# A change to a kernel

A Trainium2 kernel in Tile. Each change is traced through the code before it is run; then its result is given, and at the end why.

## The inputs

From the reference program:

~~~python
D_MODEL = 1024
BATCH = 1
SEQ = 512
DEPTH = 2
N_EVEN = (DEPTH + 1) // 2
N_ODD = DEPTH // 2
EPS = 1e-6
S5_WIDTH = D_MODEL // 2
S5_GROUP = 16
S5_GROUPS = S5_WIDTH // S5_GROUP
S5_STATE = 64
DT_MIN = 1e-3
DT_MAX = 1e-1
SWA_HEADS = 8
SWA_HEAD_DIM = 64
SWA_WIDTH = SWA_HEADS * SWA_HEAD_DIM
DILATED_CONFIGS = ((128, 1), (512, 4), (2048, 16))
SWA_BLOCK = 128
ROPE_THETA = 10000.0
EVEN_IN = S5_WIDTH + 3 * SWA_WIDTH
EVEN_MIX = S5_WIDTH + SWA_WIDTH
MLSTM_HEADS = 8
MLSTM_HEAD_DIM = D_MODEL // MLSTM_HEADS
MLSTM_WIDTH = MLSTM_HEADS * MLSTM_HEAD_DIM
MLSTM_CHUNK = 64
CONV_WIDTH = 4
ODD_IN = 4 * MLSTM_WIDTH + 2 * MLSTM_HEADS
MLP_HIDDEN = 4 * D_MODEL
kernel_name = 'hybrid_s5_dilated_swa_mlstm_trunk'
~~~

The reference program's inputs, by name, type and shape:

~~~text
x: float32 [1, 512, 1024]
norm_mix_g: float32 [2, 1024]
norm_mlp_g: float32 [2, 1024]
mlp_w1: float32 [2, 1024, 4096]
mlp_w2: float32 [2, 4096, 1024]
ev_w_in: float32 [1, 1024, 2048]
s5_a_re: float32 [1, 32, 64]
s5_a_im: float32 [1, 32, 64]
s5_log_dt: float32 [1, 32]
s5_b_re: float32 [1, 32, 64, 16]
s5_b_im: float32 [1, 32, 64, 16]
s5_c_re: float32 [1, 32, 16, 64]
s5_c_im: float32 [1, 32, 16, 64]
s5_d: float32 [1, 512]
s5_w_glu: float32 [1, 512, 512]
swa_q_g: float32 [1, 64]
swa_k_g: float32 [1, 64]
ev_w_out: float32 [1, 1024, 1024]
od_w_in: float32 [1, 1024, 4112]
od_b_gates: float32 [1, 16]
od_conv_w: float32 [1, 4, 2048]
od_conv_b: float32 [1, 2048]
od_head_g: float32 [1, 1024]
od_w_out: float32 [1, 1024, 1024]
~~~

## The kernel

This version passes the check below. Parts that the changes do not touch are left out, as marked.

~~~python
import math
from contextlib import ExitStack
import numpy as np
import concourse.bass as bass
import concourse.tile as tile
from concourse import mybir
from concourse._compat import with_exitstack
F32 = mybir.dt.float32
F32R = mybir.dt.float32r
I32 = mybir.dt.int32
AF = mybir.ActivationFunctionType
ALU = mybir.AluOpType
AX = mybir.AxisListType
P = 128
T = 512
D = 1024
KT = D // P
EPS = 1e-6
NEG = -1e30
MAGIC = 12582912.0
RSQ = float(0x5F3759DF)
ODD_SEQ = ("z0 v0 N0 g0 v1 v2 v3 q0 c0 k0 q1 s0 k1 n0 q2 s1 k2 n1 o0 h0 q3 s2 k3 n2 o1 h1 q4 s3 k4 n3 "
           "v4 v5 v6 v7 o2 h2 q5 s4 k5 n4 o3 h3 q6 s5 k6 n5 o4 h4 q7 s6 k7 n6 o5 h5 o6 s7 h6 n7 o7 h7")
EVEN_SEQ = ("u0 C0 a0 K0 E0 b0 u1 n0 T0 a2 C1 u2 E1 v0 v1 K1 C2 u3 E2 v2 B0 B1 v3 O0 K2 T1 b2 n2 a1 r0 C3 B2 r2 E3 a3 b1 B3 O1 K3 b3 "
            "h0 n3 h1 G0 n1 h2 h3 T2 h4 X h5 h6 h7 T3 G1 r1 h8 h9 h10 h11 h12 r3 O2 h13 h14 h15 h16 h17 h18 O3 h19 h20 h21 h22 h23 h24 h25 h26 h27 h28 "
            "h29 G2 G3 h30 h31 h32 Y h33 h34 ")
OUT_ORDER = (0, 4, 6, 3, 2, 5, 1, 7)
EXTRA = {"PN": list(range(8)), "QADD": [False, True], "SQL": [False, True], "PPOW": [False, True], "TS": [True]}
class Slab:
    def __init__(self, tiles):
        self.tiles = tiles
        self.pos = [0] * len(tiles)
    def mark(self):
        return list(self.pos)
    def reset(self, m):
        self.pos = list(m)
    def get(self, shape, dt=None):
        n = int(np.prod(shape[1:]))
        for i, t in enumerate(self.tiles):
            if self.pos[i] + n <= T:
                ap = t[:, self.pos[i]:self.pos[i] + n]
                self.pos[i] += n
                if dt is not None:
                    ap = ap.bitcast(dt)
                if len(shape) == 3:
                    ap = ap.rearrange("p (a b) -> p a b", b=shape[2])
                return ap
        raise ValueError("slab")
class Trunk:
    def __init__(self, ctx, tc, a, out, dbg=None, stop=None):
        self.ctx, self.tc, self.nc = ctx, tc, tc.nc
        self.a, self.out, self.dbg, self.stop = a, out, dbg or {}, stop
        self.n = 0
        self.cp = ctx.enter_context(tc.tile_pool(name="cp", bufs=1))
        self.wp = ctx.enter_context(tc.tile_pool(name="wp", bufs=3))
        self.tp = ctx.enter_context(tc.tile_pool(name="tp", bufs=2))
        self.ps = ctx.enter_context(tc.tile_pool(name="ps", bufs=2, space=bass.MemoryType.PSUM))
    def t(self, pool, shape, tag, dt=F32, bufs=None):
        self.n += 1
        kw = {} if bufs is None else {"bufs": bufs}
        return pool.tile(list(shape), dt, tag=tag, name=f"{tag}_{self.n}", **kw)
    def c(self, shape, name, dt=F32):
        return self.t(self.cp, shape, name, dt, 1)
    def tmp(self, tag, shape=(P, T), dt=F32, bufs=2):
        return self.t(self.tp, shape, tag, dt, bufs)
    def skip(self, pool, n):
        self.nc.gpsimd.memset(self.t(pool, (P, n // 4), "skip", F32, 1), 0.0)
    def acc(self):
        return self.t(self.ps, (P, T), "acc", F32, 4)
    def psa(self, shape=(P, T)):
        return self.t(self.ps, shape, "psa", F32, 2)
    def psb(self, shape=(P, T)):
        return self.t(self.ps, shape, "psb", F32, 2)
    def tt(self, o, x, y, op):
        return self.nc.vector.tensor_tensor(out=o, in0=x, in1=y, op=op)
    def mul(self, o, x, y):
        return self.tt(o, x, y, ALU.mult)
    def add(self, o, x, y):
        return self.tt(o, x, y, ALU.add)
    def sub(self, o, x, y):
        return self.tt(o, x, y, ALU.subtract)
    def stt(self, o, x, s, y, op0, op1):
        return self.nc.vector.scalar_tensor_tensor(out=o, in0=x, scalar=s, in1=y, op0=op0, op1=op1)
    def ts(self, o, x, s1, op0, s2=None, op1=None):
        if s2 is None:
            return self.nc.vector.tensor_scalar(out=o, in0=x, scalar1=s1, scalar2=None, op0=op0)
        return self.nc.vector.tensor_scalar(out=o, in0=x, scalar1=s1, scalar2=s2, op0=op0, op1=op1)
    def act(self, o, x, f, bias=0.0, scale=1.0, accum=None):
        kw = {} if accum is None else {"accum_out": accum}
        return self.nc.scalar.activation(o, x, f, bias=bias, scale=scale, **kw)
    def copy_act(self, o, x):
        return self.nc.scalar.activation(o, x, AF.Copy)
    def mm(self, o, l, r, start, stop):
        return self.nc.tensor.matmul(o, l, r, start=start, stop=stop)
    def dma(self, o, i):
        return self.nc.sync.dma_start(out=o, in_=i)
    def dump(self, name, ap):
        if name in self.dbg:
            self.nc.sync.dma_start(out=self.dbg[name], in_=ap)
    AHEAD_DMA = 3
    AHEAD_SPLIT = 2
    RAW_BUFS = 3
    MORE_DMA = 1
    def w_init(self, units):
        self.wp2 = None
        self.units, self.wi, self.wd, self.wsx = units, 0, 0, 0
        self.raw, self.split = {}, {}
    def w_dma(self, n):
        while self.wd < n:
            r = self.t(self.wp, (P, 1024), "wr", F32, self.RAW_BUFS)
            u = self.units[self.wd]
            self.dma(r, u() if callable(u) else u)
            self.raw[self.wd] = r
            self.wd += 1
# ... lines 115 to 127 left out
    def w_next(self):
        self.w_pump()
        u = self.split.pop(self.wi)
        self.wi += 1
        self.w_pump()
        return u
    def mm3(self, acc, wh, wl, ah, al, first, last):
        self.mm(acc, wh, ah, first, False)
        self.mm(acc, wh, al, False, False)
        self.mm(acc, wl, ah, False, last)
    def proj(self, acts, acc=None, first=True, last=True, ks=range(KT), order=None):
        acc = acc if acc is not None else self.acc()
        h, l = self.w_next()
        ks = list(ks)
        order = list(order if order is not None else range(len(ks)))
        for n, i in enumerate(order):
            s = slice(i * P, (i + 1) * P)
            ah, al = acts[ks[i]]
            self.mm3(acc, h[:, s], l[:, s], ah, al, first and n == 0, last and n == len(ks) - 1)
        return acc
    def prep(self, k, gi, sq=True):
        g = self.gain[:, gi, k:k + 1]
        x = self.x[k]
        if k == 0:
            self.hgs = self.t(self.hp, (P, 16, T), "hg", F32R, 1)
        hi, lo = self.hgs[:, k], self.hgs[:, 8 + k]
        self.act(hi, x, AF.Identity, scale=g)
        self.stt(lo, x, g, hi.bitcast(F32), ALU.mult, ALU.subtract)
        self.hg[k] = (hi, lo)
        if sq:
            self.sumsq(k, gi)
    def sumsq(self, k, gi):
        x = self.x[k]
        if gi == 0 and self.SSPE:
            sq = self.tmp("ev", bufs=3)
            self.act(sq, x, AF.Square)
            if k == 0:
                self.ssp = self.psb()
            for b in range(4):
                self.mm(self.ssp[:, b:b + 1], sq[:, b * P:(b + 1) * P], self.onec, k == 0 and b == 0, k == KT - 1 and b == 3)
        elif k == 0:
            self.ss = self.tmp("ss", bufs=1)
            self.act(self.ss, x, AF.Square)
        else:
            sq = self.tmp("ev", bufs=3)
            self.act(sq, x, AF.Square)
            self.add(self.ss, self.ss, sq)
    def rsqrt(self, v, pool, tag):
# ... lines 176 to 182 left out
        for _ in range(3):
# ... lines 184 to 187 left out
    def spread(self, col):
        p = self.psb()
        for b in range(4):
            self.mm(p[:, b * P:(b + 1) * P], col[:, b:b + 1].to_broadcast([P, P]), self.ident, True, True)
        r = self.tmp("r", bufs=1)
        self.copy_act(r, p)
        return r
    def norm_cols(self):
        p, self.ssp = getattr(self, 'ssp', None), None
        if p is None:
            p = self.psb()
            for b in range(4):
                self.mm(p[:, b:b + 1], self.ss[:, b * P:(b + 1) * P], self.onec, True, True)
        self.vc = self.tmp("vc", (P, 4), bufs=1)
        self.ts(self.vc, p[:, 0:4], EPS, ALU.add)
    def norm_finish(self):
        self.norm_cols()
        self.rc = self.rsqrt(self.vc, self.tp, "rc")
        self.r = self.spread(self.rc)
    def norm_finish_sq(self):
        self.norm_cols()
        rc2 = self.tmp("rc2", (P, 4), bufs=1)
        self.nc.vector.reciprocal(out=rc2, in_=self.vc)
        return self.spread(rc2)
    def mlp(self, nxt):
        with self.tc.tile_pool(name="mp", bufs=1) as mp:
            for half in range(2):
                s = []
                for m in range(16):
                    z = self.proj(self.hg)
                    if half == 0 and m == 1:
                        r2 = self.norm_finish_sq()
                    rr = self.tmp("rr")
                    self.act(rr, z, AF.Relu)
                    sh = self.t(mp, (P, T), f"sh{m}", F32R)
                    sl = self.t(mp, (P, T), f"sl{m}", F32R)
                    self.act(sh, rr, AF.Square)
                    sf = self.tmp("sf")
                    self.mul(sf, rr, z)
                    self.sub(sl, sf, sh.bitcast(F32))
                    s.append((sh, sl))
                for m in range(KT):
                    o = self.proj(s, first=True, last=False, ks=range(0, 8))
                    self.proj(s, acc=o, first=False, last=True, ks=range(8, 16))
                    e = self.tmp("ev", bufs=3)
                    self.mul(e, o, r2)
                    self.add(self.x[m], self.x[m], e)
                    if half == 1:
                        self.prep(m, nxt)
    TS_AT = (2, 5, 8, 11, 14, 17, 20, 23)
    def t_sums(self, mp, u):
        q = [self.t(mp, (P, 1024), f"tq{n}", bufs=1) for n in range(4)]
        for n in range(4):
            self.dma(q[n], self.a["w2s"][n, u])
        b11, b12, b21, b22 = q
        self.sub(b11, b12, b11)
        self.sub(b12, b22, b12)
        self.sub(b22, b22, b11)
        self.sub(b21, b22, b21)
        for n, r in ((1, b11), (3, b12), (2, b22), (4, b21)):
            d = self.t(self.dp, (P, 1024), f"T{n}_{u}", bufs=1)
            self.dma(d, r)
            self.tq[n, u] = d
    def x_rows(self, i):
        n, t = i // 4, i % 4
        p = self.psb()
        for k in range(4):
            self.nc.tensor.transpose(p[:, k * P:(k + 1) * P], self.x[4 * n + k][:, t * P:(t + 1) * P], self.ident)
        if n == 0:
            r = self.tmp(("ss", "r", "sf", "sf")[t], bufs=(1, 1, 2, 2)[t])
        else:
            r = self.xt(t)
        self.copy_act(r, p)
        self.xr[t, n] = r
    def s_raw(self, i, k):
        first, second = slice(0, 256), slice(256, 512)
        lo, hi = self.sq[k], self.sq[16 + k]
        return {1: lo[:, first], 2: hi[:, first], 3: hi[:, first], 4: hi[:, second],
                5: lo[:, second], 6: hi[:, second], 7: lo[:, first]}[i]
    def prod_unit(self, mp, i, u, accs):
        h, l = self.w_next()
        for k2 in range(2):
            k = 2 * u + k2
            raw = self.s_raw(i, k)
            sp = self.t(mp, (P, 2, 256), "sp", F32R, 5)
            sh, sl = sp[:, 0], sp[:, 1]
            self.copy_act(sh, raw)
            self.sub(sl, raw, sh.bitcast(F32))
            a, b, c, d = self.s_raw(1, k), self.s_raw(5, k), self.s_raw(2, k), self.s_raw(4, k)
            if i == 1:
                self.sub(a, a, b)
                self.add(b, b, d)
            elif i == 4:
                self.sub(d, d, a)
            elif i == 2:
                self.sub(c, c, d)
            s = slice(k2 * T, (k2 + 1) * T)
            for m in range(2):
                ms = slice(m * P, (m + 1) * P)
                self.mm(accs[m], sh[:, ms], h[:, s], k == 0, False)
                self.mm(accs[m], sh[:, ms], l[:, s], False, False)
                self.mm(accs[m], sl[:, ms], h[:, s], False, k == 15)
    def prod_out(self, i, accs):
        def up(t, n, y, c):
            x = self.xr[t, n]
            self.stt(x, y, c[:, t:t + 1], x, ALU.mult, ALU.add)
            if i in self.DONE[t // 2, n]:
                self.dma(self.out[2 * t + n], x)
        for m in range(2):
            y = accs[m]
            if i == 1:
                e = self.pe[m] = self.tmp(("rA", "rB")[m], bufs=1)
                self.copy_act(e, y)
                up(m, 0, y, self.rc2)
            elif i == 4:
                up(2 + m, 0, y, self.nrc2)
            elif i == 6:
                self.add(self.pe[m], self.pe[m], y)
            elif i == 7:
                v = self.pv[m] = self.tmp(("qs", "qv")[m], bufs=1)
                self.add(v, self.pe[m], y)
                up(2 + m, 0, v, self.rc2)
            elif i == 5:
                self.add(self.pv[m], self.pv[m], y)
                self.add(self.pe[m], self.pe[m], y)
                up(2 + m, 1, self.pv[m], self.rc2)
                up(m, 1, self.pe[m], self.rc2)
            else:
                up(m, 0 if i == 2 else 1, y, self.rc2)
    PRODS = (1, 4, 6, 7, 5, 2, 3)
    DONE = {(0, 0): (2,), (0, 1): (3,), (1, 0): (7,), (1, 1): (5,)}
    def mlp_rows(self):
        self.tq, self.xr, self.pe, self.pv = {}, {}, {}, {}
        with self.tc.tile_pool(name="mp", bufs=1) as mp:
            self.sq = []
            p1 = None
            for m in range(32):
                z = self.proj(self.hg)
                if m == 1:
                    self.norm_cols()
                    rc2 = self.tmp("rc2", (P, 8), bufs=1)
                    self.rc2, self.nrc2 = rc2[:, 0:4], rc2[:, 4:8]
                    self.nc.vector.reciprocal(out=self.rc2, in_=self.vc)
                    self.ts(self.nrc2, self.rc2, -1.0, ALU.mult)
                rr = self.tmp("rr")
                self.act(rr, z, AF.Relu)
                s = self.t(mp, (P, T), f"s{m}")
                self.act(s, rr, AF.Square)
                self.sq.append(s)
                if 2 <= m < 10:
                    self.x_rows(m - 2)
                if m in self.TS_AT:
                    self.t_sums(mp, self.TS_AT.index(m))
                if m > 16 and m % 2:
                    p1 = p1 or [self.psa(), self.psa()]
                    self.prod_unit(mp, 1, (m - 17) // 2, p1)
            self.prod_out(1, p1)
            for i in self.PRODS[1:]:
                accs = [self.acc(), self.acc()]
                for u in range(8):
                    self.prod_unit(mp, i, u, accs)
                self.prod_out(i, accs)
    def rows_units(self):
        a = self.a
        un = []
        for m in range(32):
            un.append(a["w1"][1, m])
            if m > 16 and m % 2:
                un.append(a["w2s"][0, (m - 17) // 2])
        src = {4: 4, 6: 2, 7: 3, 5: 1, 2: None, 3: None}
        for i in self.PRODS[1:]:
            q = src[i]
            for u in range(8):
                if i == 2:
                    un.append(a["w2s"][2, u])
                elif i == 3:
                    un.append(a["w2s"][3, u])
                else:
                    un.append(lambda q=q, u=u: self.tq[q, u])
        return un
    def out_proj(self, acts, gi, order=range(KT)):
        for m in range(KT):
            o = self.proj(acts, order=order)
            self.add(self.x[m], self.x[m], o)
            self.prep(m, gi)
    def exp_acc(self, pool, y, z):
        n = list(z.shape)
        mk = pool.mark()
        k, f, i = pool.get(n), pool.get(n), pool.get(n, I32)
        self.ts(k, z, 1.4426950408889634, ALU.mult, MAGIC, ALU.add)
        self.ts(k, k, MAGIC, ALU.subtract, 127.0, ALU.min)
# ... lines 379 to 391 left out
    def sincos(self, pool, sn, cs, th):
        n = list(th.shape)
        mk = pool.mark()
        k, r, r2, ps, pc, q, aa, bb, e = [pool.get(n) for _ in range(9)]
        self.ts(k, th, 0.6366197723675814, ALU.mult, MAGIC, ALU.add)
        self.ts(k, k, MAGIC, ALU.subtract)
        self.stt(r, k, -1.5703125, th, ALU.mult, ALU.add)
        self.stt(r, k, -4.83751296997070312e-4, r, ALU.mult, ALU.add)
        self.stt(r, k, -7.54978994154e-8, r, ALU.mult, ALU.add)
        self.mul(r2, r, r)
        self.ts(ps, r2, -1.9515295891e-4, ALU.mult, 8.3321608736e-3, ALU.add)
        self.mul(ps, ps, r2)
        self.stt(ps, ps, -1.6666654611e-1, r2, ALU.add, ALU.mult)
        self.mul(ps, ps, r)
        self.add(ps, ps, r)
        self.ts(pc, r2, 2.443315711809948e-5, ALU.mult, -1.388731625493765e-3, ALU.add)
        self.mul(pc, pc, r2)
        self.stt(pc, pc, 4.166664568298827e-2, r2, ALU.add, ALU.mult)
        self.stt(pc, pc, -0.5, r2, ALU.add, ALU.mult)
        self.ts(pc, pc, 1.0, ALU.add)
        self.ts(q, k, 0.25, ALU.mult, MAGIC, ALU.add)
# ... lines 413 to 416 left out
        self.ts(bb, aa, 4.0, ALU.is_equal)
        self.sub(e, e, bb)
        self.ts(bb, aa, 1.0, ALU.is_equal)
        self.mul(bb, bb, q)
        self.mul(aa, pc, e)
        self.mul(cs, ps, bb)
        self.sub(cs, aa, cs)
        self.mul(aa, ps, e)
        self.mul(sn, pc, bb)
        self.add(sn, aa, sn)
        pool.reset(mk)
    def s5_params(self, pool):
        G = 32
        u = lambda name, shape=(P, G): self.t(pool, shape, "s5_" + name)
        lp = Slab([self.tmp("rA", bufs=1), self.tmp("rB", bufs=1), self.tmp("qs", bufs=1)])
        prm = self.prm
        are, aim, ldt = prm[:, 0], prm[:, 1], prm[:, 2]
        w = lambda name, shape=(P, G): lp.get(shape)
        dt = w("dt")
        self.exp_acc(lp, dt, ldt)
# ... lines 437 to 532 left out
    def ypair(self, k):
        return self.t(self.zp, (P, 2, T), f"y{k}", F32R)
    def xt(self, k):
        return self.t(self.cp, (P, T), f"x{k}", F32, 1)
    def s5_rot(self, pool, Q):
        nc = self.nc
        gs = slice(8 * Q, 8 * Q + 8)
        v3 = lambda t: t.rearrange("p (g k) -> p g k", k=64)
        A, S = v3(self.xt(6)), v3(self.xt(7))
# ... lines 542 to 557 left out
        E = self.t(pool, (P, 2, 8, 64), "E", bufs=2)
# ... lines 559 to 563 left out
    def powers(self, pool, Q, o, x1, x2, lr, li, cuts):
        gs = slice(8 * Q, 8 * Q + 8)
        for lo, hi in zip(cuts, cuts[1:]):
            n = hi - lo
            v = lambda l: l[:, lo:hi, gs].rearrange("p i g -> p g i").unsqueeze(3).to_broadcast([P, 8, n, 16])
            xv = lambda x: x.unsqueeze(2).to_broadcast([P, 8, n, 16])
            w = self.t(pool, (P, 8, 4, 16), "w1")
            self.mul(o[:, :, lo:hi], xv(x1), v(lr))
            self.mul(w[:, :, 0:n], xv(x2), v(li))
            self.add(o[:, :, lo:hi], o[:, :, lo:hi], w[:, :, 0:n])
    def s5_pow_b(self, pool, Q):
        B = self.t(pool, (P, 4, 8, 16), "bin", bufs=2)
        self.dma(B, self.a["s5_bc"][Q])
        Z = self.t(pool, (P, 8, 8, 16), "Z")
        self.powers(pool, Q, Z, B[:, 0], B[:, 1], self.lrr, self.lsr, (0, 4, 7))
        self.copy_act(Z[:, :, 7], B[:, 0])
        BT = self.t(pool, (P, 8, P), "BT")
# ... lines 581 to 587 left out
    def s5_pow_c(self, pool, Q):
        B = self.s5b[Q]
        dd = self.t(pool, (P, 2, 16), "dd")
        CG = self.t(pool, (P, 8, 9, 16), "CG", bufs=2)
        self.mul(dd, self.s5d[:, Q].unsqueeze(2).to_broadcast([P, 2, 16]), self.eye.unsqueeze(1).to_broadcast([P, 2, 16]))
        self.powers(pool, Q, CG, B[:, 2], B[:, 3], self.la, self.lb, (0, 3, 6, 9))
        self.s5z[Q] = (CG, dd)
    def s5_mats(self, pool, Q):
        CG, dd = self.s5z.pop(Q)
        b1 = self.s5b.pop(Q).rearrange("p n g c -> p (n g c)")
        KS = self.ypair(Q % 2 + 2).bitcast(F32)[:, 0, 0:2 * P]
        KS3 = KS.rearrange("p (h s) -> p h s", s=P)
        DT = self.DT[Q % 2]
# ... lines 601 to 613 left out
    def s5_lift(self, pool, Q):
        U = self.t(pool, (P, 8, 64), "U", bufs=4)
        d = self.t(self.dp, (8, 16, 8, 64), "dl", bufs=4)
        self.dma(d.rearrange("j c g k -> (c g) j k"), self.ul[Q])
        self.dma(U.rearrange("p g k -> p (g k)"), d.rearrange("j c g k -> (j c) (g k)"))
        self.s5u[Q] = U
    def s5_in(self, pool, Q):
        gs = slice(8 * Q, 8 * Q + 8)
        BT = self.s5bt.pop(Q)
# ... lines 623 to 625 left out
        E = self.s5e.pop(Q)
        U = self.s5u[Q]
# ... lines 628 to 632 left out
        w1 = self.t(pool, (P, T), "wi")
        w2 = self.xt(3)
# ... lines 635 to 639 left out
        W = self.t(pool, (P, T), "W", bufs=2)
        self.nc.vector.tensor_tensor_scan(out=W, data0=rho.rearrange("p g k -> p (g k)"), data1=w1, initial=0.0, op0=ALU.mult, op1=ALU.add)
        x1 = self.t(pool, (P, T), "wi")
# ... lines 643 to 647 left out
        X = self.t(pool, (P, 8, 64), "W", bufs=2)
# ... lines 649 to 653 left out
    def s5_out(self, pool, Q):
        CG, DT = self.s5c.pop(Q)
        U, X = self.s5u.pop(Q), self.s5x.pop(Q)
# ... lines 657 to 661 left out
        Y = self.xt(Q)
# ... lines 663 to 669 left out
    def s5_gelu(self, zp, Q):
        yl = self.s5yl.pop(Q)
        self.act(yl, yl, AF.Gelu_apprx_tanh)
        y = self.ypair(Q)
        gh, gl = y[:, 0], y[:, 1]
        self.copy_act(gh, yl)
        self.sub(gl, yl, gh.bitcast(F32))
        self.yg[Q] = (yl, gh, gl)
    def s5_glu(self, zp):
        acts = [(self.yg[k][1], self.yg[k][2]) for k in range(4)]
        accs = []
# ... lines 681 to 688 left out
        for m in range(4):
# ... lines 690 to 698 left out
            self.mix[m] = (yh, yl)
    def qk_unit(self, i, isk, half, tag, bufs):
        z = self.proj(self.hg)
        s = self.tmp(tag, bufs=bufs)
        self.act(s, z, AF.Square)
        c = (self.kp if isk else self.qp)[2 * i + half]
        self.copy_act(c, z)
        return c, s
    def qk_a(self, i, isk):
        self.qk[i, isk] = [self.qk_unit(i, isk, 0, "ev", 3)]
    def qk_b(self, i, isk):
        (A, sa), (B, sb) = self.qk[i, isk][0], self.qk_unit(i, isk, 1, "rr", 2)
        if self.QADD:
            self.add(sa, sa, sb)
        self.qk[i, isk] = [A, B, (sa,) if self.QADD else (sa, sb)]
# ... lines 714 to 729 left out
    def qk_rot(self, i, isk):
        A, B, _, ye = self.qk.pop((i, isk))
# ... lines 732 to 736 left out
        cc = self.tmp("qv", bufs=1)
# ... lines 738 to 752 left out
        for half, r in ((0, rA), (64, rB)):
            dst = self.kp if isk else self.qp
            for hp in range(2):
                self.dma(dst[2 * i + hp][half:half + 64], r[64 * hp:64 * hp + 64])
    def v_unit(self, acts, accs, u):
        h, l = self.w_next()
        for k2 in range(2):
            k = 2 * u + k2
            ah, al = acts[k]
            s = slice(k2 * T, (k2 + 1) * T)
            for b in range(4):
                bs = slice(b * P, (b + 1) * P)
                self.mm(accs[b], ah[:, bs], h[:, s], k == 0, False)
                self.mm(accs[b], ah[:, bs], l[:, s], False, False)
                self.mm(accs[b], al[:, bs], h[:, s], False, k == KT - 1)
    LAG = 2
    PPOW = True
    TS = True
    SQL = False
    QADD = False
    PN = 5
    EVD = [1]
    SSPE = False
    DTQ = "gpsimd"
    def hgt(self, i):
        return self.ats[:, i]
    def att_init(self):
        self.at_steps = [(h, b) for h in range(8) for b in range(4)]
        self.at_p, self.at_qm, self.at_t, self.at_n = {}, {}, {}, 0
        self.ats = self.t(self.hp, (P, 16, T), "hg", F32, 1)
        m = [self.hgt(13), self.hgt(14), self.hgt(15)]
        self.dma(m[0][:, 0:384], self.a["amask"][:, 0:384])
        self.dma(m[1][:, 0:384], self.a["amask"][:, 384:768])
        self.dma(m[2], self.a["amask"][:, 768:1280])
        self.at_mask = [m[0][:, 0:P], m[0][:, P:3 * P], m[1][:, 0:3 * P], m[2]]
# ... lines 788 to 809 left out
    def att_trans(self, h, b):
        at = self.at_t[h] = self.ats[:, 4 * (h % 2):4 * (h % 2) + 4]
        t = self.psb()
        p = self.at_p.pop((h, b))
        for k in range(b + 1):
            self.nc.tensor.transpose(t[:, k * P:(k + 1) * P], p[:, k * P:(k + 1) * P], self.ident)
        dst, src = at[:, 0:b + 1, b * P:(b + 1) * P], t[:, 0:(b + 1) * P].rearrange("p (k q) -> p k q", q=P)
        if b in self.EVD:
            self.nc.vector.tensor_copy(out=dst, in_=src)
        else:
            self.copy_act(dst, src)
    def att_pv(self, h):
# ... lines 822 to 827 left out
        R = self.psb()
# ... lines 829 to 839 left out
    def att_step(self, i):
        if i == 0:
            self.att_init()
        n = len(self.at_steps)
        if i < n:
            self.att_scores(*self.at_steps[i])
        j = i - self.LAG - 1
        if 0 <= j < n and self.at_steps[j][1] == 3 and self.at_steps[j][0] % 2:
            self.att_pv(self.at_steps[j][0])
        if 0 <= i - self.LAG < n:
            self.att_trans(*self.at_steps[i - self.LAG])
    def even(self):
        nc = self.nc
        self.mix, self.qk = {}, {}
        self.s5b, self.s5bt = {}, {}
        self.s5c, self.s5u, self.s5x, self.s5yl, self.s5e, self.s5z, self.yg, self.ul = {}, {}, {}, {}, {}, {}, {}, {}
        with ExitStack() as es:
            zp = self.zp = es.enter_context(self.tc.tile_pool(name="zp", bufs=1))
            qp = es.enter_context(self.tc.tile_pool(name="qkv", bufs=1))
            self.qp = [self.t(qp, (P, T), f"q{h}") for h in range(4)]
            self.kp = [self.t(qp, (P, T), f"k{h}") for h in range(4)]
            s5s = ExitStack()
            sp = s5s.enter_context(self.tc.tile_pool(name="s5", bufs=1))
            self.DT = [self.t(sp, (P, 8, P), f"DT{i}") for i in range(2)]
            for d in self.DT:
                nc.gpsimd.memset(d, 0.0)
            for k in range(KT):
                if k == self.PN:
                    self.s5_params(sp)
                self.prep(k, 0, not self.SQL)
            if self.SQL:
                for k in range(KT):
                    self.sumsq(k, 0)
            def u_proj(m):
                z = self.proj(self.hg)
                if m == 0:
                    self.norm_finish()
                ul = self.xt(4 + m % 2).rearrange("p (j k) -> p j k", j=8)
                self.mul(ul, z.rearrange("p (k j) -> p j k", j=8), self.r.rearrange("p (k j) -> p j k", j=8))
                self.ul[m] = ul
                self.s5_lift(sp, m)
            accs = []
            def v_step(u):
                if u == 0:
                    accs.extend(self.acc() for _ in range(4))
                self.v_unit(self.hg, accs, u)
                if u == 3:
                    self.V = [self.xt(4), self.xt(5), self.t(qp, (P, T), "V2"), self.t(qp, (P, T), "V3")]
                    for b in range(4):
                        self.act(self.V[b], accs[b], AF.Copy, scale=self.rc[:, b:b + 1])
            def s5_done():
                s5s.close()
                self.ap = es.enter_context(self.tc.tile_pool(name="at", bufs=1))
                self.skip(self.ap, 128)
            def glu():
                self.s5_glu(zp)
                self.x_load((0, 1, 2, 3, 6, 7))
            fn = dict(u=u_proj, v=v_step, C=lambda q: self.s5_pow_b(sp, q), K=lambda q: self.s5_pow_c(sp, q), E=lambda q: self.s5_rot(sp, q),
                      T=lambda q: self.s5_mats(sp, q), B=lambda q: self.s5_in(sp, q), O=lambda q: self.s5_out(sp, q),
                      G=lambda q: self.s5_gelu(zp, q), a=lambda n: self.qk_a(n % 2, n // 2), b=lambda n: self.qk_b(n % 2, n // 2),
                      n=lambda n: self.qk_norm(n % 2, n // 2), r=lambda n: self.qk_rot(n % 2, n // 2),
                      h=self.att_step, X=s5_done, Y=glu)
            for step in EVEN_SEQ.split():
                fn[step[0]](*([int(step[1:])] if len(step) > 1 else []))
            self.x_load((4, 5))
            self.out_proj([self.mix[k] for k in range(8)], 1, OUT_ORDER)
    KS4 = 0.25 * (P ** -0.5)
    def gates(self, mp, z):
# ... lines 908 to 929 left out
        last = lambda ap: c4(ap)[:, :, P - 1]
# ... lines 931 to 945 left out
        self.ts(na[R8], A[R8], -1.0, ALU.mult)
        dsc = self.t(self.dp, (8, 2, T), "scr")
        dsd = self.t(self.dp, (8, 4), "scd")
        self.dma(dsc[:, 0], na[R8])
        self.dma(dsc[:, 1], it[R8])
        self.dma(dsd, dc)
        self.scr = dsc
        self.dec = self.t(mp, (P, 8, 4), "dec")
        self.dma(self.dec.rearrange("p h c -> p (h c)"), dsd.rearrange("h c -> (h c)").unsqueeze(0).to_broadcast([P, 32]))
        wr = self.tmp("ev", bufs=3)
        self.sub(c4(wr), c4(pk), bc(al))
        self.act(pk[32:40], wr[R8], AF.Exp)
        fl = self.tmp("ev", bufs=3)
        self.add(fl[R8], b[R8], A[R8])
        self.act(pk[64:72], fl[R8], AF.Exp, scale=-1.0)
        self.pk = pk
    def gate_cols(self, mp):
        nc, pk = self.nc, self.pk
        p = self.psb()
        for c in range(4):
            nc.tensor.transpose(p[:, c * 72:(c + 1) * 72], pk[:, c * P:(c + 1) * P], self.ident[0:72, 0:72])
        self.col = self.t(mp, (P, 4, 72), "col")
        nc.vector.tensor_copy(out=self.col.rearrange("p c k -> p (c k)"), in_=p[:, 0:288])
    def qk_evac(self, mp, z, ti, tag, bufs):
        zb = self.t(mp, (P, T + 4), "zb", bufs=2)
        self.nc.gpsimd.memset(zb[:, 0:4], 0.0)
        self.mul(zb[:, 4:T + 4], z, self.r)
        c = self.tmp("sf")
        self.act(c, zb[:, 4:T + 4], AF.Identity, bias=self.cvb[:, ti:ti + 1], scale=self.cvw[:, ti, 3:4])
        for j in range(3):
            self.stt(c, zb[:, 1 + j:1 + j + T], self.cvw[:, ti, j:j + 1], c, ALU.mult, ALU.add)
        th = self.tmp("rr")
        self.act(th, c, AF.Tanh, scale=0.5)
        o = self.t(mp, (P, T), tag, bufs=bufs)
        self.stt(o, th, 1.0, c, ALU.add, ALU.mult)
        return o
    def odd(self):
        nc = self.nc
        es = ExitStack()
        mp = es.enter_context(self.tc.tile_pool(name="ml", bufs=1))
        ot = es.enter_context(self.tc.tile_pool(name="mo", bufs=1))
# ... lines 987 to 1000 left out
        self.V = None
        accs = []
        def v_part(u):
            if u % 4 == 0:
                accs[:] = [self.acc() for _ in range(4)]
            self.v_unit(self.hg, accs, u % 4)
            if u % 4 == 3:
                self.V = V = self.t(mp, (P, 4, 4, 129), "V", bufs=1)
                nc.gpsimd.memset(V[:, :, :, 128:129], 1.0)
                for b in range(4):
                    self.act(V[:, b, :, 0:P], accs[b].rearrange("p (h e) -> p h e", e=P), AF.Copy, scale=self.rc[:, b:b + 1])
        def z_part(_):
            z = self.proj(self.hg)
            self.gz = self.tmp("ev", bufs=3)
            self.copy_act(self.gz[0:40], z[0:40])
        def q_part(h):
            z = self.proj(self.hg)
            na = self.t(mp, (P, T), "na", bufs=2)
            it = self.t(mp, (P, T), "it", bufs=2)
            self.dma(na, self.scr[h, 0:1].to_broadcast([P, T]))
            self.dma(it, self.scr[h, 1:2].to_broadcast([P, T]))
            st[h] = dict(na=na, it=it, q=self.qk_evac(mp, z, h, "q", 2))
        def k_part(h):
            z = self.proj(self.hg)
            st[h]["k"] = self.qk_evac(mp, z, 8 + h, "k", 2)
        def s_part(h):
# ... lines 1027 to 1029 left out
            S = self.psa()
            for c in range(4):
                cs = slice(c * P, (c + 1) * P)
                self.mm(S[:, cs], k[:, cs], q[:, cs], True, True)
            KTp = self.psb()
            for c in range(3):
                cs = slice(c * P, (c + 1) * P)
                nc.tensor.transpose(KTp[:, cs], k[:, cs], self.ident)
            dx = self.t(mp, (P, T), "dx", bufs=2)
            for c in range(4):
# ... lines 1040 to 1042 left out
            self.stt(dx, S, self.KS4, dx, ALU.mult, ALU.mult)
            KTs = self.t(mp, (P, 3 * P), "KT", bufs=2)
            self.copy_act(KTs, KTp[:, 0:3 * P])
            qi = self.t(mp, (P, T), "qi")
            self.mul(qi[:, P:T], q[:, P:T], s["it"][:, P:T])
            wV = self.t(mp, (P, 3, 129), "wV", bufs=2)
            for c in range(3):
                self.act(wV[:, c], s["V"][:, c, h % 4], AF.Copy, scale=self.col[:, c, 32 + h:33 + h])
            s.update(dx=dx, KT=KTs, qi=qi, wV=wV)
        def n_part(h):
            s = st[h]
            U = self.psb()
            for c in range(3):
                self.mm(U[:, c * 129:(c + 1) * 129], s["KT"][:, c * P:(c + 1) * P], s["wV"][:, c], True, True)
            C = []
            for c in range(3):
                Cc = self.t(mp, (P, 129), "C", bufs=4)
                u = U[:, c * 129:(c + 1) * 129]
                if c == 0:
                    nc.vector.tensor_copy(out=Cc, in_=u)
                else:
                    self.stt(Cc, C[-1], self.dec[:, h, c:c + 1], u, ALU.mult, ALU.add)
                C.append(Cc)
            N = [self.psa(), self.psa()]
            o = lambda c: N[c // 2][:, (c % 2) * 129:(c % 2) * 129 + 129]
            for c in range(4):
                cs = slice(c * P, (c + 1) * P)
                self.mm(o(c), s["dx"][:, cs], s["V"][:, c, h % 4], True, c == 0)
                if c > 0:
                    self.mm(o(c), s["qi"][:, cs], C[c - 1], False, True)
            D = self.t(mp, (P, 4), "D", bufs=2)
            ms = self.t(mp, (P, 4), "ms", bufs=2)
            for n in range(2):
                nc.vector.tensor_copy(out=D[:, 2 * n:2 * n + 2], in_=N[n][:, 0:258].rearrange("p (c k) -> p c k", k=129)[:, :, 128])
            for c in range(4):
                tr = self.t(mp, (P, P), "tr", bufs=2)
                self.act(tr, o(c)[:, 0:P], AF.Square, accum=ms[:, c:c + 1])
            self.stt(D, D, -1.0, D, ALU.mult, ALU.max)
            self.tt(D, D, self.col[:, :, 64 + h], ALU.max)
# ... lines 1082 to 1089 left out
        def o_part(h):
            z = self.proj(self.hg)
            th = self.t(mp, (P, T), "th", bufs=2)
            self.mul(th, z, self.r)
            self.act(th, th, AF.Tanh, scale=0.5)
            st[h]["th"] = th
        def h_part(h):
            s = st[h]
            p = self.psb()
            for c in range(4):
                cs = slice(c * P, (c + 1) * P)
                nc.tensor.transpose(p[:, cs], s["hn"][:, cs], self.ident)
            y = self.tmp("ev", bufs=3)
            self.stt(y, s["th"], 1.0, p, ALU.add, ALU.mult)
            yh = self.t(ot, (P, T), f"mh{h}", F32R)
# ... lines 1105 to 1109 left out
            st.pop(h)
        fn = dict(z=z_part, N=lambda _: self.norm_finish(), g=lambda _: self.gates(mp, self.gz), c=lambda _: self.gate_cols(mp),
                  v=v_part, q=q_part, k=k_part, s=s_part, n=n_part, o=o_part, h=h_part)
        for step in ODD_SEQ.split():
            fn[step[0]](int(step[1:]))
        self.out_proj([mix[k] for k in range(8)], 3)
        es.close()
    def run(self):
        nc = self.nc
        a = self.a
        self.x = [None] * KT
        self.prm = self.c((P, 3, 32), "prm")
        self.dma(self.prm, a["s5_par"])
        self.x_load([0])
        self.gain = self.c((P, 4, KT), "gain")
        self.w_init(self.unit_list())
        self.w_dma(1)
        self.dma(self.gain, a["gain"])
        self.x_load(range(1, 5))
        cst = self.c((P, P + 24), "cst")
        self.dma(cst, a["cst"])
        self.x_load(range(5, 8))
        self.ident, self.onec, self.bones, self.sgn = cst[:, 0:P], cst[:, P:P + 1], cst[:, P + 1:P + 5], cst[:, P + 5:P + 6]
        self.hm, self.eye = cst[:, P + 6:P + 8], cst[:, P + 8:P + 24]
        self.w_dma(2)
        self.s5d = self.c((P, 4, 2), "s5d")
        self.dma(self.s5d, a["s5d"])
        qkg = self.c((P, 4), "qkg")
        self.dma(qkg, a["qkg"])
        rot = self.c((P, 2, T), "rot")
        self.dma(rot, a["rot"])
        self.cos, self.sin = rot[:, 0], rot[:, 1]
        self.ts(qkg[:, 0:2], qkg[:, 0:2], 0.125, ALU.mult)
        self.qkg = qkg
        self.pwh = self.c((P, 4, 4), "pwh")
        nc.gpsimd.memset(self.pwh, -0.5)
        self.dp = self.ctx.enter_context(self.tc.tile_pool(name="dp", bufs=1, space=bass.MemoryType.DRAM))
        self.hp = self.ctx.enter_context(self.tc.tile_pool(name="hp", bufs=1))
        self.hg = [None] * KT
        self.even()
        if self.stop == "l0mix":
            return self.finish()
        self.wp2 = self.ctx.enter_context(self.tc.tile_pool(name="wp2", bufs=1))
        self.mlp(2)
        if self.stop == "l0":
            return self.finish()
        self.odd()
        if self.stop == "l1mix":
            return self.finish()
        self.mlp_rows()
    def unit_list(self):
        a = self.a
        units = []
        for step in EVEN_SEQ.split():
            if step[0] in "uvab":
                n = int(step[1])
                i = {"u": n, "v": 12 + n, "a": 4 + 2 * (n % 2) + 4 * (n // 2), "b": 5 + 2 * (n % 2) + 4 * (n // 2)}[step[0]]
                units.append(a["w_l0"][i])
        units += [a["w_l0"][i] for i in range(16, 26)]
        mlp = lambda l: [a["w1"][l, h * 16 + m] if ph == 0 else a["w2"][h, m] for h in range(2) for ph in range(2) for m in range(16)]
        units += mlp(0)
        base = {"z": 0, "v": 1, "q": 9, "k": 17, "o": 25}
        units += [a["w_l1"][base[step[0]] + int(step[1:])] for step in ODD_SEQ.split() if step[0] in base]
        units += [a["w_l1"][33 + m] for m in range(8)]
        units += self.rows_units()
        return units
    def x_load(self, ks):
        for k in ks:
            self.x[k] = self.xt(k)
            self.dma(self.x[k], self.a["xT"][k])
    def finish(self):
        for k in range(KT):
            self.dma(self.out[k], self.x[k])
def layout(inputs):
    f = np.float32
    i = {k: np.asarray(v) for k, v in inputs.items()}
    a = {}
    cc = np.ascontiguousarray
    a["xT"] = cc(i["x"][0].T.reshape(KT, P, T))
    g = np.stack([i["norm_mix_g"][0], i["norm_mlp_g"][0], i["norm_mix_g"][1], i["norm_mlp_g"][1]])
    a["gain"] = cc(g.reshape(4, KT, P).transpose(2, 0, 1))
    def std(w):
        kt, mt = w.shape[0] // P, w.shape[1] // P
        return w.reshape(kt, P, mt, P).transpose(2, 1, 0, 3).reshape(mt, P, kt * P)
    def mov(w):
        n = w.shape[1] // T
        return w.reshape(4, 2, P, n, T).transpose(3, 0, 2, 1, 4).reshape(4 * n, P, 2 * T)
    perm = np.arange(512).reshape(4, 8, 16).transpose(0, 2, 1).reshape(512)
    w = i["ev_w_in"][0]
    idx = lambda base, t, half: (base + (4 * t + np.arange(4))[:, None] * 64 + 32 * half + np.arange(32)[None]).reshape(-1)
    order = np.concatenate([perm] + [idx(b, t, hf) for b in (512, 1024) for t in range(2) for hf in range(2)])
    ws = [std(w[:, order]), mov(w[:, 1536:2048])]
    glu = i["s5_w_glu"][0][perm][:, perm]
    ws.append(std(glu).reshape(2, 2, P, 512).transpose(0, 2, 1, 3).reshape(2, P, 1024))
    wo = i["ev_w_out"][0]
    ws.append(std(np.concatenate([wo[0:512][perm], wo[512:]], 0)))
    a["w_l0"] = cc(np.concatenate(ws, 0))
    a["w1"] = cc(np.stack([std(i["mlp_w1"][l]) for l in range(2)]))
    a["w2"] = cc(i["mlp_w2"][0].reshape(2, 2, 8, P, 8, P).transpose(0, 4, 1, 3, 2, 5).reshape(2, 16, P, 1024))
    a["w2s"] = cc(i["mlp_w2"][1].reshape(2, 8, 2, P, 2, T).transpose(0, 4, 1, 3, 2, 5).reshape(4, 8, P, 1024))
    w = i["od_w_in"][0]
    gw = np.zeros((D, P), f)
    gw[:, 0:8] = w[:, 4096:4104]
    gw[:, 32:40] = w[:, 4104:4112]
    a["w_l1"] = cc(np.concatenate([std(gw), mov(w[:, 2048:3072]), std(w[:, 0:1024]), std(w[:, 1024:2048]),
                                   std(w[:, 3072:4096]), std(i["od_w_out"][0])], 0))
    a["gb"] = cc(i["od_b_gates"][0].reshape(2, 8).T)
    a["cvw"] = cc(i["od_conv_w"][0].reshape(4, 16, P).transpose(2, 1, 0))
    a["cvb"] = cc(i["od_conv_b"][0].reshape(16, P).T)
    a["hgn"] = cc(i["od_head_g"][0].reshape(8, P).T)
    rst = np.ones((8, T), f)
    rst[:, ::P] = 0.0
    a["rst"] = rst
    a["cmask"] = np.where(np.arange(P)[:, None] <= np.arange(P)[None], f(0), f(NEG)).astype(f)
    two = lambda z: np.concatenate([z, z], 0)
    a["s5_par"] = cc(np.stack([two(i["s5_a_re"][0].T), two(i["s5_a_im"][0].T),
                               np.repeat(i["s5_log_dt"][0][None], P, 0)], 1))
    br, bi = [i[k][0].transpose(1, 0, 2) for k in ("s5_b_re", "s5_b_im")]
    cr, ci = [i[k][0].transpose(2, 0, 1) for k in ("s5_c_re", "s5_c_im")]
    st = lambda x, y: np.concatenate([x, y], 0)
    bcs = np.stack([st(br, bi), st(bi, br), st(cr, ci), st(ci, cr)], 1)
    a["s5_bc"] = cc(bcs.reshape(P, 4, 4, 8, 16).transpose(2, 0, 1, 3, 4))
    s5d = np.zeros((4, 32, 4, 2), f)
    s5d[:, 0:16] = i["s5_d"][0].reshape(4, 2, 4, 16).transpose(2, 3, 0, 1)
    a["s5d"] = s5d.reshape(P, 4, 2)
    qg, kg = i["swa_q_g"][0], i["swa_k_g"][0]
    a["qkg"] = cc(np.stack([np.tile(z, 4) for z in (qg[:32], qg[32:], kg[:32], kg[32:])], 1))
# ... lines 1237 to 1249 left out
    a["rot"] = cc(np.stack([np.tile(np.cos(ang).T, (4, 1)), np.tile(np.sin(ang).T, (4, 1))], 1).astype(f))
# ... lines 1251 to 1261 left out
def trunk_kernel(ctx, tc, a, out, dbg=None, stop=None):
    Trunk(ctx, tc, a, out, dbg, stop).run()
def kernel(**inputs):
    import concourse.bacc as bacc
    from concourse.bass_utils import run_bass_kernel_spmd
    arrays = layout(inputs)
    nc = bacc.Bacc("TRN2", target_bir_lowering=False, num_devices=1)
    aps = {k: nc.dram_tensor("in_" + k, v.shape, mybir.dt.from_np(v.dtype), kind="ExternalInput").ap() for k, v in arrays.items()}
    out = nc.dram_tensor("out_dram", (KT, P, T), F32, kind="ExternalOutput").ap()
    with tile.TileContext(nc, schedule_with_timeline_sim=True) as tc:
        trunk_kernel(tc, aps, out)
    r = run_bass_kernel_spmd(nc, [{"in_" + k: v for k, v in arrays.items()}], core_ids=[0])
    return np.ascontiguousarray(r.results[0]["out_dram"].reshape(4, 2, P, T).transpose(0, 2, 1, 3)).reshape(1, T, D)
~~~

## The check

Each version is built for the chip and then run in the instruction-level simulator with its race detector on. The run must end, and the outputs must be finite and agree with the reference within bounds. A version can fail by a data race, a semaphore race, a deadlock, NaN or inf, wrong values, a read of memory that it has not written, or a refusal by the build. The simulator fills memory that was never written with NaN and refuses most reads of bytes that still belong to an earlier tile. Tile gives a tile its slot at its first write; tiles of one tag take their slots in the order in which the code first writes them, while other ready work may be reordered; a deadlock over slots is found when the kernel is built. The race detector takes semaphore waits and drains, with what follows from them, as order. Queue order serves between TensorE's matmuls and transposes, except in the row-tile case below; on another engine it does not order a compute instruction's write after an earlier compute instruction's read, whatever the distance. It also counts as data races, when nothing orders them, two engines on one PSUM bank and 32-partition quadrant, reads included; two matmuls from different row tiles of one tiling mode into one bank and quadrant; and two Pool instructions in which different Q7 cores both read or both write the same 16 partitions, the cores being counted from each operand's start partition. A wait on an engine's compute instruction covers its earlier compute instructions. Most reads of SBUF or PSUM bytes last written under another tensor's name are refused, padding included.

## Change 1, to the kernel above

~~~diff
--- before.py
+++ after.py
@@ -19,7 +19,7 @@
 NEG = -1e30
 MAGIC = 12582912.0
 RSQ = float(0x5F3759DF)
-ODD_SEQ = ("z0 v0 N0 g0 v1 v2 v3 q0 c0 k0 q1 s0 k1 n0 q2 s1 k2 n1 o0 h0 q3 s2 k3 n2 o1 h1 q4 s3 k4 n3 "
+ODD_SEQ = ("v0 v1 z0 N0 g0 v2 v3 q0 k0 q1 c0 s0 k1 n0 q2 s1 k2 n1 o0 h0 q3 s2 k3 n2 o1 h1 q4 s3 k4 n3 "
            "v4 v5 v6 v7 o2 h2 q5 s4 k5 n4 o3 h3 q6 s5 k6 n5 o4 h4 q7 s6 k7 n6 o5 h5 o6 s7 h6 n7 o7 h7")
 EVEN_SEQ = ("u0 C0 a0 K0 E0 b0 u1 n0 T0 a2 C1 u2 E1 v0 v1 K1 C2 u3 E2 v2 B0 B1 v3 O0 K2 T1 b2 n2 a1 r0 C3 B2 r2 E3 a3 b1 B3 O1 K3 b3 "
             "h0 n3 h1 G0 n1 h2 h3 T2 h4 X h5 h6 h7 T3 G1 r1 h8 h9 h10 h11 h12 r3 O2 h13 h14 h15 h16 h17 h18 O3 h19 h20 h21 h22 h23 h24 h25 h26 h27 h28 "
@@ -209,46 +209,21 @@
         rc2 = self.tmp("rc2", (P, 4), bufs=1)
         self.nc.vector.reciprocal(out=rc2, in_=self.vc)
         return self.spread(rc2)
-    def mlp(self, nxt):
-        with self.tc.tile_pool(name="mp", bufs=1) as mp:
-            for half in range(2):
-                s = []
-                for m in range(16):
-                    z = self.proj(self.hg)
-                    if half == 0 and m == 1:
-                        r2 = self.norm_finish_sq()
-                    rr = self.tmp("rr")
-                    self.act(rr, z, AF.Relu)
-                    sh = self.t(mp, (P, T), f"sh{m}", F32R)
-                    sl = self.t(mp, (P, T), f"sl{m}", F32R)
-                    self.act(sh, rr, AF.Square)
-                    sf = self.tmp("sf")
-                    self.mul(sf, rr, z)
-                    self.sub(sl, sf, sh.bitcast(F32))
-                    s.append((sh, sl))
-                for m in range(KT):
-                    o = self.proj(s, first=True, last=False, ks=range(0, 8))
-                    self.proj(s, acc=o, first=False, last=True, ks=range(8, 16))
-                    e = self.tmp("ev", bufs=3)
-                    self.mul(e, o, r2)
-                    self.add(self.x[m], self.x[m], e)
-                    if half == 1:
-                        self.prep(m, nxt)
     TS_AT = (2, 5, 8, 11, 14, 17, 20, 23)
-    def t_sums(self, mp, u):
+    def t_sums(self, mp, l, u):
         q = [self.t(mp, (P, 1024), f"tq{n}", bufs=1) for n in range(4)]
         for n in range(4):
-            self.dma(q[n], self.a["w2s"][n, u])
+            self.dma(q[n], self.a["w2s"][l, n, u])
         b11, b12, b21, b22 = q
         self.sub(b11, b12, b11)
         self.sub(b12, b22, b12)
         self.sub(b22, b22, b11)
         self.sub(b21, b22, b21)
         for n, r in ((1, b11), (3, b12), (2, b22), (4, b21)):
-            d = self.t(self.dp, (P, 1024), f"T{n}_{u}", bufs=1)
+            d = self.t(self.dp, (P, 1024), f"T{l}_{n}_{u}", bufs=1)
             self.dma(d, r)
-            self.tq[n, u] = d
-    def x_rows(self, i):
+            self.tq[l, n, u] = d
+    def x_rows(self, l, i):
         n, t = i // 4, i % 4
         p = self.psb()
         for k in range(4):
@@ -256,9 +231,27 @@
         if n == 0:
             r = self.tmp(("ss", "r", "sf", "sf")[t], bufs=(1, 1, 2, 2)[t])
         else:
-            r = self.xt(t)
+            r = self.xt(4 * l + t)
         self.copy_act(r, p)
         self.xr[t, n] = r
+    def x_cols(self, k):
+        n = k // 4
+        p = self.psb() if k % 2 == 0 else self.psa()
+        for t in range(4):
+            self.nc.tensor.transpose(p[:, t * P:(t + 1) * P], self.xr[t, n][:, (k % 4) * P:(k % 4 + 1) * P], self.ident)
+        return p
+    def x_back(self, n):
+        p = {}
+        for k in range(4 * n, 4 * n + 4):
+            p[k] = self.x_cols(k)
+            if n == 0:
+                self.x[k] = self.xt(4 + k)
+                self.copy_act(self.x[k], p[k])
+        for k in range(4 * n, 4 * n + 4):
+            if n == 1:
+                self.x[k] = self.xt(k - 4)
+                self.copy_act(self.x[k], p[k])
+            self.prep(k, 2)
     def s_raw(self, i, k):
         first, second = slice(0, 256), slice(256, 512)
         lo, hi = self.sq[k], self.sq[16 + k]
@@ -287,11 +280,11 @@
                 self.mm(accs[m], sh[:, ms], h[:, s], k == 0, False)
                 self.mm(accs[m], sh[:, ms], l[:, s], False, False)
                 self.mm(accs[m], sl[:, ms], h[:, s], False, k == 15)
-    def prod_out(self, i, accs):
+    def prod_out(self, i, accs, last):
         def up(t, n, y, c):
             x = self.xr[t, n]
             self.stt(x, y, c[:, t:t + 1], x, ALU.mult, ALU.add)
-            if i in self.DONE[t // 2, n]:
+            if last and i in self.DONE[t // 2, n]:
                 self.dma(self.out[2 * t + n], x)
         for m in range(2):
             y = accs[m]
@@ -316,8 +309,8 @@
                 up(m, 0 if i == 2 else 1, y, self.rc2)
     PRODS = (1, 4, 6, 7, 5, 2, 3)
     DONE = {(0, 0): (2,), (0, 1): (3,), (1, 0): (7,), (1, 1): (5,)}
-    def mlp_rows(self):
-        self.tq, self.xr, self.pe, self.pv = {}, {}, {}, {}
+    def mlp(self, l):
+        self.xr, self.pe, self.pv = {}, {}, {}
         with self.tc.tile_pool(name="mp", bufs=1) as mp:
             self.sq = []
             p1 = None
@@ -335,35 +328,37 @@
                 self.act(s, rr, AF.Square)
                 self.sq.append(s)
                 if 2 <= m < 10:
-                    self.x_rows(m - 2)
+                    self.x_rows(l, m - 2)
                 if m in self.TS_AT:
-                    self.t_sums(mp, self.TS_AT.index(m))
+                    self.t_sums(mp, l, self.TS_AT.index(m))
                 if m > 16 and m % 2:
                     p1 = p1 or [self.psa(), self.psa()]
                     self.prod_unit(mp, 1, (m - 17) // 2, p1)
-            self.prod_out(1, p1)
+            self.prod_out(1, p1, l)
             for i in self.PRODS[1:]:
                 accs = [self.acc(), self.acc()]
                 for u in range(8):
                     self.prod_unit(mp, i, u, accs)
-                self.prod_out(i, accs)
-    def rows_units(self):
+                self.prod_out(i, accs, l)
+                if l == 0 and i in (2, 3):
+                    self.x_back(i - 2)
+    def mlp_units(self, l):
         a = self.a
         un = []
         for m in range(32):
-            un.append(a["w1"][1, m])
+            un.append(a["w1"][l, m])
             if m > 16 and m % 2:
-                un.append(a["w2s"][0, (m - 17) // 2])
+                un.append(a["w2s"][l, 0, (m - 17) // 2])
         src = {4: 4, 6: 2, 7: 3, 5: 1, 2: None, 3: None}
         for i in self.PRODS[1:]:
             q = src[i]
             for u in range(8):
                 if i == 2:
-                    un.append(a["w2s"][2, u])
+                    un.append(a["w2s"][l, 2, u])
                 elif i == 3:
-                    un.append(a["w2s"][3, u])
+                    un.append(a["w2s"][l, 3, u])
                 else:
-                    un.append(lambda q=q, u=u: self.tq[q, u])
+                    un.append(lambda q=q, u=u: self.tq[l, q, u])
         return un
     def out_proj(self, acts, gi, order=range(KT)):
         for m in range(KT):
@@ -1010,7 +1005,7 @@
                 for b in range(4):
                     self.act(V[:, b, :, 0:P], accs[b].rearrange("p (h e) -> p h e", e=P), AF.Copy, scale=self.rc[:, b:b + 1])
         def z_part(_):
-            z = self.proj(self.hg)
+            z = self.proj(self.hg, acc=self.psa())
             self.gz = self.tmp("ev", bufs=3)
             self.copy_act(self.gz[0:40], z[0:40])
         def q_part(h):
@@ -1146,17 +1141,18 @@
         self.dp = self.ctx.enter_context(self.tc.tile_pool(name="dp", bufs=1, space=bass.MemoryType.DRAM))
         self.hp = self.ctx.enter_context(self.tc.tile_pool(name="hp", bufs=1))
         self.hg = [None] * KT
+        self.tq = {}
         self.even()
         if self.stop == "l0mix":
             return self.finish()
         self.wp2 = self.ctx.enter_context(self.tc.tile_pool(name="wp2", bufs=1))
-        self.mlp(2)
+        self.mlp(0)
         if self.stop == "l0":
             return self.finish()
         self.odd()
         if self.stop == "l1mix":
             return self.finish()
-        self.mlp_rows()
+        self.mlp(1)
     def unit_list(self):
         a = self.a
         units = []
@@ -1166,12 +1162,11 @@
                 i = {"u": n, "v": 12 + n, "a": 4 + 2 * (n % 2) + 4 * (n // 2), "b": 5 + 2 * (n % 2) + 4 * (n // 2)}[step[0]]
                 units.append(a["w_l0"][i])
         units += [a["w_l0"][i] for i in range(16, 26)]
-        mlp = lambda l: [a["w1"][l, h * 16 + m] if ph == 0 else a["w2"][h, m] for h in range(2) for ph in range(2) for m in range(16)]
-        units += mlp(0)
+        units += self.mlp_units(0)
         base = {"z": 0, "v": 1, "q": 9, "k": 17, "o": 25}
         units += [a["w_l1"][base[step[0]] + int(step[1:])] for step in ODD_SEQ.split() if step[0] in base]
         units += [a["w_l1"][33 + m] for m in range(8)]
-        units += self.rows_units()
+        units += self.mlp_units(1)
         return units
     def x_load(self, ks):
         for k in ks:
@@ -1205,8 +1200,7 @@
     ws.append(std(np.concatenate([wo[0:512][perm], wo[512:]], 0)))
     a["w_l0"] = cc(np.concatenate(ws, 0))
     a["w1"] = cc(np.stack([std(i["mlp_w1"][l]) for l in range(2)]))
-    a["w2"] = cc(i["mlp_w2"][0].reshape(2, 2, 8, P, 8, P).transpose(0, 4, 1, 3, 2, 5).reshape(2, 16, P, 1024))
-    a["w2s"] = cc(i["mlp_w2"][1].reshape(2, 8, 2, P, 2, T).transpose(0, 4, 1, 3, 2, 5).reshape(4, 8, P, 1024))
+    a["w2s"] = cc(i["mlp_w2"].reshape(2, 2, 8, 2, P, 2, T).transpose(0, 1, 5, 2, 4, 3, 6).reshape(2, 4, 8, P, 1024))
     w = i["od_w_in"][0]
     gw = np.zeros((D, P), f)
     gw[:, 0:8] = w[:, 4096:4104]
~~~

### Trace

1. The diff in order.
 - `ODD_SEQ`: v0 v1 before z0; c0 after q1.
 - The old `mlp` (tags sh/sl, `a["w2"]`) goes.
 - `t_sums` gains `l`: `a["w2s"][l, n, u]`, DRAM tags `T{l}_{n}_{u}`, keys `tq[l, n, u]`.
 - `x_rows` gains `l`: `self.xt(4 * l + t)`.
 - `x_cols` and `x_back` are new: PSUM tags psb/psa, tags x0..x7, hg, ss, ev.
 - `prod_out` gains `last`, gating the output DMA.
 - `mlp(l)` replaces `mlp_rows`; `x_back(i - 2)` follows products 2 and 3 when l is 0.
 - `mlp_units(l)` replaces `rows_units`.
 - `z_part` accumulates in `psa`.
 - `run`: `self.tq = {}`, `mlp(0)`, `mlp(1)`. `layout`: `w2s` of shape (2, 4, 8, P, 1024), no `w2`.

2. Host layout. `mlp_w2` is (2, 4096, 1024); 4096 = 2·8·2·128 and 1024 = 2·512, so the reshape fits. Transpose `(0, 1, 5, 2, 4, 3, 6)` gives l, a, b, u, P, k2, T. The removed one gave a, b, u, P, k2, T, so each layer has the former layout behind a leading l. The only printed users of `w2` are removed with it.

3. Do the weight units match consumption? In `mlp(0)`, each m from 0 to 31 takes one unit in `proj`; odd m from 17 to 31 takes another in `prod_unit`, and `mlp_units` appends in that order: 40 units, then 6·8 = 48. The odd units are built from `ODD_SEQ` itself, so the v/z swap moves both sides. The first callable unit is number 40 of the block; `t_sums` runs at m = 2, 5, ..., 23, so `tq[0, q, u]` exists for all u before a prefetch of four units reaches there. `w_pump` is left out, but `AHEAD_DMA = 3` and `MORE_DMA = 1` are printed and the same layout served layer 1. `self.tq` is set once, before `even()`, and the l key keeps the layers apart.

4. SBUF space for the layer-0 `mp` pool. Tags s0..s31 take 32·2 KiB = 64, tq 4·4 = 16, sp 5·2 = 10: 90 KiB instead of 64. The pools open around it (cp, wp, tp, ps, dp, hp, wp2) are those open around the layer-1 block, which needed the same 90 KiB. zp, qkv and at close with the ExitStack in `even`. It fits where layer 1 fitted; DRAM grows by 32 more tiles of 512 KiB.

5. `x_rows` for l = 0. i = 0..3 transposes x[0..3] into tags ss, r, sf, sf. Is the old ss still wanted? `norm_cols` reads it at m = 1 and `x_rows` begins at m = 2. The new block never spreads into r and has no sf user. i = 4..7 (m = 6..9) transposes x[4..7] and writes tags x0..x3; x[0..3] were last read by i = 0..3 and by earlier preps. Nothing later needs the old x[0..3].

6. When are the rows complete? Column half 0: product 1 does `up(m, 0)`, product 4 and product 7 do `up(2 + m, 0)`, product 2 does `up(m, 0)`. So after 2 in the order 1, 4, 6, 7, 5, 2, 3 all four blocks of half 0 are final. Half 1: product 5 updates all four and product 3 finishes m = 0, 1. `x_back(0)` after 2 and `x_back(1)` after 3 agree with that and with `DONE`.

7. `x_back(0)`, first trip k = 0: `x_cols(0)` takes psb and transposes xr[0..3, 0], columns 0..127, to p columns t·128. That is feature block 0 against 512 tokens, the layout of x[0]. The copy goes to tag x4, whose old x[4] was last read by `x_rows(4..7)`. k = 3 takes psa and tag x7. Does prep(0) overwrite a row tile? `sumsq` allocates "ss", the slot of xr[0, 0], but only in the second loop, after all four `x_cols`. The hg slot: its old readers are the 32 `proj` calls, all earlier. For k = 1..3, sq goes through ev.

8. `x_back(1)`: p[4], p[6] in psb, p[5], p[7] in psa, four live at once with two slots each, exactly filling both tags. The second loop writes xt(0) only after all four `x_cols` have been issued, so the slot of xr[0, 1] is freed by transposes that depend on no copy of the second loop. No cycle. At k = 4 prep keeps `self.hgs` from k = 0; ss is accumulated to k = 7.

9. Swapped homes: afterwards x[0..3] live in x4..x7 and x[4..7] in x0..x3. `out_proj` adds in place through `self.x[m]`. In `mlp(1)`, half-1 rows go to xt(4 + t), i.e. the slots of x[0..3], last read by `x_rows` i = 0..3. With the old xt(t) they would have displaced x[4..7]; the `4 * l` closes it.

10. Odd order: v0 takes four acc slots and holds them to v3. Could z0 then starve? It now uses `acc=self.psa()`, a tag emptied by the x_back copies. v3's copy needs `self.rc`, made by N0 through psb; g0 follows z0 and N0. v0 and v1 read hg 0..3, v2 and v3 hg 4..7, all written under the new hg tile. The acc slots of products 2 and 3 are freed by their `up` calls, independent of the v matmuls. PSUM stays at 4 + 2 + 2 banks, one tile per bank, which matches the Trainium skill's eight 2 KiB banks.

11. c0 after q1: `gate_cols` reads `pk`, and `self.col` is first read by s0, still later. The lines of `gates` that allocate pk are left out, so whether pk shares a tag with qk_evac is not visible. Even a shared slot would be freed by c0's transposes, which need only pk and a psb bank, not k0 or q1.

12. Values. rc2 is a per-token column, multiplying row blocks t; r² times relu(z)² is the same factor the old block applied along the free axis. For l = 0 `last` is falsy, so `out` is not written early; for l = 1 it is written as before. rc2's tag is allocated once per layer with shape (P, 8), and N0 writes vc and rc, not rc2, so product 3 keeps its scale. The seven-product scheme adds some rounding in layer 0, at fp32 scale with split operands.

13. New instructions on engines: transposes of fp32 SBUF into PSUM and ScalarE copies from PSUM to SBUF, both forms legal. Tile derives the waits from the tiles, for the slot handovers above too.

14. Weighing: no fault found in printed lines. The riskiest access is the reuse of ss and x0..x3 as both row and column tiles; the two-loop form of `x_back`, with prep and `xt(k - 4)` behind all `x_cols`, closes it. What remains is rounding growth and the unseen pk. The forecast is a pass.

Verdict before the run: it passes the check (chance of passing: 84 in 100).

### Result

The version passed the check.

## Why change 1 passed

A near version deadlocked:

~~~text
DeadlockException: Deadlock detected!
Tile x0_1710_8105 (needed by I-8106, InstActivation from kernel.py::92) is waiting for a slot of tag 'x0' of pool 'cp' (bufs=1); all of that tag's slots are held by x0_1144_5442.
Tile x1_1718_8147 (needed by I-8148, InstActivation from kernel.py::92) is waiting for a slot of tag 'x1' of pool 'cp' (bufs=1); all of that tag's slots are held by x1_1146_5449.
Tile psb_1725_8184 (needed by I-8185, InstMatmult from kernel.py::230) is waiting for a slot of tag 'psb' of pool 'ps' (bufs=2); all of that tag's slots are held by psb_1709_8100, psb_1717_8142.
[cut]
~~~

From that version to this one:

~~~diff
--- before.py
+++ after.py
@@ -224,5 +224,5 @@
             self.dma(d, r)
             self.tq[l, n, u] = d
-    def x_rows(self, i):
+    def x_rows(self, l, i):
         n, t = i // 4, i % 4
         p = self.psb()
@@ -232,5 +232,5 @@
             r = self.tmp(("ss", "r", "sf", "sf")[t], bufs=(1, 1, 2, 2)[t])
         else:
-            r = self.xt(t)
+            r = self.xt(4 * l + t)
         self.copy_act(r, p)
         self.xr[t, n] = r
@@ -329,5 +329,5 @@
                 self.sq.append(s)
                 if 2 <= m < 10:
-                    self.x_rows(m - 2)
+                    self.x_rows(l, m - 2)
                 if m in self.TS_AT:
                     self.t_sums(mp, l, self.TS_AT.index(m))
~~~

The most fragile place is `x_rows` in the second block, `mlp(1)`. `x_back` leaves the residual with swapped homes: `self.xt(4 + k)` puts x[0..3] in tags x4..x7, and `self.xt(k - 4)` puts x[4..7] in x0..x3. Each of the trips i = 4..7 then transposes one 128-column block of each of x[4..7] and copies the result to a new row tile. `r = self.xt(4 * l + t)` puts those rows in x4..x7, whose tiles x[0..3] were last read by trips 0..3.

The near version wrote `r = self.xt(t)`. Its trip 4 copy needs tag x0 while x[4], likely x0_1144_5442, must still be read by later trips. The message shows the rest: copy I-8106 waits for x0, I-8148 for x1, so psb_1709_8100 and psb_1717_8142 are not freed, and transpose I-8185 gets no psb slot. That transpose and its successors are the reads that would release x0 and x1, so the cycle is closed. The pairing of tiles with trips is likely; the message does not name them.

The deciding rule is in the message and code: a `bufs=1` tag gives its next slot only after every reader of the old tile. In the kernel before the change, `xt(t)` was safe because x[4..7] still lived in x4..x7. For l = 0 the same homes hold.

On a chip. No chip run of this version is shown, and a pass in the simulator leaves that open.

The trace in hindsight. The forecast was right. Step 9 decided it: it tracked the swapped homes after `x_back` and saw that the old `xt(t)` "would have displaced x[4..7]", closing it with `4 * l`; the near version's deadlock confirms that line. Step 14 named the reuse of ss and x0..x3 as row and column tiles as the riskiest access, closed by the two-loop form of `x_back`; steps 7 and 8 show that closing, step 8 with four live PSUM tiles on two psb and two psa slots. The counts agree: 40 + 48 weight units, 90 KiB against 64. Steps 3 and 11 rested partly on left-out lines (`w_pump`, `gates`); the pass settles those doubts for this build, as it does the acc and psa order in step 10.

To carry over. When a change moves live data to other tags and runs the same helper in both layers, list for each call which tile sits in the tag being rewritten and whether later trips of that loop still read it. Check the PSUM slots that the waiting copies hold as well.
